# A change to a kernel

A Trainium2 kernel in Tile. Each change is traced through the code before it is run; then its result is given, and at the end why.

## The inputs

From the reference program:

~~~python
D_MODEL = 1024
BATCH = 1
SEQ = 512
DEPTH = 1
GRID_W = 64
CTX_LEN = 256
GLA_HEADS = 4
GLA_DK = 64
GLA_DV = 128
GLA_KEY = GLA_HEADS * GLA_DK
GLA_VAL = GLA_HEADS * GLA_DV
GLA_RANK = 16
GLA_CHUNK = 64
GATE_NORMALIZER = 16.0
POOL_WINDOWS = (2, 4, 8, 16)
POOL_GROUPS = 4
POOL_CH = 128
POOL_WIDTH = POOL_GROUPS * POOL_CH
N_BRANCHES = 2
N_EXPERTS = 16
D_EXPERT = 1024
EC_CAPACITY = 2
EPS = 1e-6
CTX_COLS = (GLA_KEY, GLA_VAL, GLA_RANK, GLA_RANK)
N_CTX_COLS = GLA_KEY + GLA_VAL + 2 * GLA_RANK
ALL_COLS = (N_CTX_COLS, GLA_KEY, GLA_VAL, POOL_WIDTH, N_BRANCHES * D_MODEL)
D_IN = N_CTX_COLS + GLA_KEY + GLA_VAL + POOL_WIDTH + N_BRANCHES * D_MODEL
DEPTH_2 = 2
HEAD_DIM = 64
ROPE_THETA = 10000.0
NORM_EPS = 1e-6
QUERY_BLOCK = 128
N_MEM = 256
SWA_HEADS = 8
SWA_KV_HEADS = 2
SWA_WINDOW = 128
NSA_HEADS = 8
NSA_KV_GROUPS = 2
NSA_CMP_BLOCK = 32
NSA_CMP_STRIDE = 16
NSA_SEL_BLOCK = 64
NSA_N_SEL = 16
NSA_WINDOW = 512
NSA_FORCE_BONUS = 1e4
MLA_HEADS = 8
N_BRANCH = 3
def setup_inputs(seed=0):
    out = dict(first_inputs(seed))
    for name, value in second_inputs(seed + 1).items():
        if name != "x":
            out[name + "_2"] = value
    return out
def setup_inputs(seed=0):
    import zlib
    import numpy as np
    out = dict(_drawn_inputs(seed))
    spreads = {}
    factors = {'ctx': 2.72,
     'c_ctx': 3.761,
     'norm1_g': 6.382,
     'norm2_g': 7.023,
     'b_decay': 6.935,
     'gla_norm_g': 8.0,
     'swa_sinks_2': 5.187,
     'nsa_pe_k_2': 8.0,
     'nsa_pe_v_2': 2.712,
     'mla_q_norm_2': 4.65,
     'mla_kv_norm_2': 2.802,
     'norm_xattn_2': 3.425}
    for name, (base, spread) in spreads.items():
        noise = np.random.default_rng([zlib.crc32(name.encode()), seed]).standard_normal(out[name].shape)
        drawn = base * np.exp(spread * noise) if base else spread * noise
        out[name] = jnp.asarray(drawn.astype(out[name].dtype))
    for name, factor in factors.items():
        out[name] = (out[name] * factor).astype(out[name].dtype)
    return out
~~~

## The kernel

This version passes the check below. Parts that the changes do not touch are left out, as marked.

~~~python
import concourse.bass as bass
import concourse.tile as tile
from concourse import mybir
F32 = mybir.dt.float32
F32R = mybir.dt.float32r
I32 = mybir.dt.int32
U8 = mybir.dt.uint8
AF = mybir.ActivationFunctionType
ALU = mybir.AluOpType
AX = mybir.AxisListType.X
P = 128
T = 512
NT = 4
CT = 256
D = 1024
ND = 8
EPS = 1e-6
NEG = -1e30
class Kern:
    def __init__(self, tc, a, out, probe=None):
        self.tc, self.nc, self.a, self.out = tc, tc.nc, a, out
        self.probe = probe or (lambda *args: None)
    def bank(self, tag, bufs):
        return self.psum.tile([P, 512], F32, tag=tag, name=tag, bufs=bufs)
    def hi_lo(self, src, hi, lo, scale=None):
        nc = self.nc
        if scale is None:
            nc.scalar.copy(hi, src)
            nc.vector.tensor_tensor(lo, src, hi.bitcast(F32), op=ALU.subtract)
        else:
            nc.scalar.activation(hi, src, AF.Copy, scale=scale)
            nc.vector.scalar_tensor_tensor(lo, src, scale, hi.bitcast(F32), op0=ALU.mult, op1=ALU.subtract)
    def wraw(self, src, r0, nk, c0, C):
        raw = self.wp.tile([P, self.WR], F32, tag="wr", name="wr", bufs=self.WRB)
        raw = raw[:, :nk * C].rearrange("p (k c) -> p k c", c=C)
        self.nc.sync.dma_start(raw, src[r0:r0 + nk * P, c0:c0 + C].rearrange("(k p) c -> p k c", p=P))
        return raw
    def wtiles(self, nk, C):
        hi = self.wp.tile([P, self.WR], F32R, tag="wh", name="wh", bufs=self.WHB)
        lo = self.wp.tile([P, self.WR], F32R, tag="wl", name="wl", bufs=self.WHB)
        return tuple(t[:, :nk * C].rearrange("p (k c) -> p k c", c=C) for t in (hi, lo))
    def wload(self, src, r0, nk, c0, C):
        raw = self.wraw(src, r0, nk, c0, C)
        hi, lo = self.wtiles(nk, C)
        self.hi_lo(raw, hi, lo)
        return hi, lo
    def mm3(self, ps, w, x, ks, start=True, stop=True):
        nc = self.nc
        n = len(ks)
        for i, (kw, kx) in enumerate(ks):
            nc.tensor.matmul(ps, w[0](kw), x[0](kx), start=start and i == 0, stop=False)
            nc.tensor.matmul(ps, w[0](kw), x[1](kx), start=False, stop=False)
            nc.tensor.matmul(ps, w[1](kw), x[0](kx), start=False, stop=stop and i == n - 1)
    def proj_T(self, ps, w, c, M, x, n0, N, nk, start=True, stop=True, k0=0):
        self.mm3(
            ps,
            tuple((lambda k, t=t: t[:, k, c:c + M]) for t in w),
            tuple((lambda k, t=t: t[:, k, n0:n0 + N]) for t in x),
            [(k, k0 + k) for k in range(nk)], start, stop,
        )
    def proj_tok(self, ps, w, c, C, x, n0, nk, start=True, stop=True, k0=0):
# ... lines 62 to 73 left out
        sq = self.sp.tile([P, 512], F32, tag="tm", name="sq", bufs=5)
        nc.scalar.activation(sq[:, :N], src, AF.Square)
        nc.vector.tensor_tensor(acc, acc, sq[:, :N], op=ALU.add)
    def rstd(self, acc, n, N, dst):
        nc = self.nc
        ps = self.bank(self.pst, 2)
        nc.tensor.matmul(ps[:, :N], self.ones, acc, start=True, stop=True)
        v, y, w = (self.tmp("rt")[:, :N] for _ in range(3))
        nc.vector.tensor_scalar(v, ps[:, :N], 1.0 / n, EPS, op0=ALU.mult, op1=ALU.add)
        nc.scalar.activation(y, v, AF.Ln)
        nc.scalar.activation(y, y, AF.Exp, scale=-0.5)
        nc.vector.tensor_tensor(w, y, y, op=ALU.mult)
        nc.vector.scalar_tensor_tensor(w, w, -0.5, v, op0=ALU.mult, op1=ALU.mult)
        nc.vector.scalar_tensor_tensor(dst, w, 1.5, y, op0=ALU.add, op1=ALU.mult)
    def load_T(self, src, ntok, dst):
        nc = self.nc
# ... lines 90 to 96 stand in the diff
        for k in range(ND):
            ps = self.bank("t", 2)
            for t in range(nt):
                nc.tensor.transpose(ps[:, t * P:(t + 1) * P], tms[t][:, k * P:(k + 1) * P], self.ident)
            (nc.scalar.copy if k % 2 else nc.vector.tensor_copy)(dst[:, k], ps[:, :ntok])
    def columns(self, name, parts):
        nc = self.nc
        n = sum(v.shape[0] // P for v in parts)
        rows = self.tmp("rows")[:, :P]
        cols = self.cst.tile([P, n], F32, name=name)
# ... lines 107 to 112 left out
        ps = self.bank(self.pst, 2)
# ... lines 114 to 116 left out
    def run(self):
        tc, nc, a = self.tc, self.nc, self.a
        with tc.tile_pool(name="cst", bufs=1) as self.cst:
            cst = self.cst
            self.pst = "t"
            self.xT = cst.tile([P, ND, T], F32, name="xT")
            self.ident = self.const("k_ident")
            self.ones = cst.tile([P, P], F32, name="ones")
            nc.vector.memset(self.ones, 1.0)
            self.block1()
            self.block2()
    def const(self, name, dt=F32, pool=None):
        src = self.a[name]
        t = (pool or self.cst).tile(list(src.shape), dt, name=name)
        self.nc.gpsimd.dma_start(t, src)
        return t
# ... lines 133 to 146 stand in the diff
        nc, a, sp = self.nc, self.a, self.sp
        cc = sp.tile([P, 2, ND], F32, name="cc")
        th = sp.tile([P, 2, ND], F32, name="cth")
        for i, n in enumerate(("c", "c_ctx")):
            nc.scalar.activation(th[:, i], self.c1[n], AF.Tanh, scale=0.5)
            nc.vector.scalar_tensor_tensor(cc[:, i], th[:, i], 1.0, self.c1[n], op0=ALU.add, op1=ALU.mult)
        nc.vector.tensor_scalar(cc, cc, 0.5, None, op0=ALU.mult)
        self.cc = cc
        row = self.cp.tile([2, 2048], F32, name="adarow")
        w = a["ada_w"][0]
# ... lines 157 to 163 stand in the diff
            nc.vector.tensor_copy(row[:, n * 512:(n + 1) * 512], ps[:2, :])
        ps = self.bank("t", 2)
        for m in range(16):
            nc.tensor.transpose(ps[:, 2 * m:2 * m + 2], row[:, m * P:(m + 1) * P], self.ident[:2, :2])
        ada = self.cst.tile([P, 2, 16], F32, name="ada01")
        b = self.c1["ada_b"][:, 0:16]
        for i in range(2):
            nc.vector.tensor_tensor(ada[:, i], ps[:, 0:32].rearrange("p (m i) -> p i m", i=2)[:, i], b, op=ALU.add)
        for i in range(2):
# ... lines 173 to 200 stand in the diff
        for k in range(ND):
            self.sq_acc(acc, x[:, k], k == 0, N)
        r = sp.tile([P, 512], F32, tag="rstd", name="rstd", bufs=1)[:, :N]
        self.rstd(acc, D, N, r)
        for k in range(ND):
            u = sp.tile([P, 512], F32, tag="tm", name="u", bufs=5)[:, :N]
            nc.vector.scalar_tensor_tensor(u, x[:, k], a[:, k:k + 1], r, op0=ALU.mult, op1=ALU.mult)
            nc.scalar.activation(hi[:, k], u, AF.Identity, bias=sh[:, k:k + 1])
            nc.vector.scalar_tensor_tensor(lo[:, k], u, sh[:, k:k + 1], hi[:, k].bitcast(F32), op0=ALU.add, op1=ALU.subtract)
    def mixer1(self):
        tc, nc, a, sp = self.tc, self.nc, self.a, self.sp
# ... lines 212 to 231 stand in the diff
                for x, o, N in both:
                    ps = self.bank("mm", 3)
                    self.proj_T(ps[:32, :N], w, 0, 32, x, 0, N, ND)
                    nc.vector.tensor_copy(rT[0:32, o:o + N], ps[:32, :N])
                for b in range(2):
                    w = self.wload(W, 0, ND, b * P, P)
                    for x, o, N in both:
                        ps = self.bank("mm", 3)
                        self.proj_T(ps[:, :N], w, 0, P, x, 0, N, ND)
                        for s in range(2):
                            src = ps[s * 64:s * 64 + 64, :N]
                            nc.scalar.copy(kd[2 * b + s][0:64, o:o + N], src)
                            nc.vector.tensor_copy(kd[2 * b + s][64:128, o:o + N], src)
                for c in range(2):
                    w = [self.wload(W, q * 512, 4, 256 + c * 256, 256) for q in range(2)]
                    for t in range(6):
                        x, n0 = (hx, t * P) if t < 4 else (hc, (t - 4) * P)
                        ps = self.bank("mm", 3)
                        for q in range(2):
                            self.proj_tok(ps[:, :256], w[q], 0, 256, x, n0, 4, start=q == 0, stop=q == 1, k0=4 * q)
# ... lines 252 to 291 stand in the diff
        W = a["w_in"][0]
        NC, NX = T // 64, CT // 64
        upb = gp.tile([33, 512], F32, name="upb")
# ... lines 295 to 298 left out
        tri = self.const("k_tri", pool=gp)
        smask = gp.tile([P, 2, T], U8, name="smask")
# ... lines 301 to 307 left out
            e = gp.tile([P, 512], F32, tag="E", name="e", bufs=2)
# ... lines 309 to 313 left out
        big = lambda tag, bufs=1: gp.tile([P, T], F32, tag=tag, name=tag, bufs=bufs)
        psq = None
        for h in range(4):
            b, s = divmod(h, 2)
            if s == 0:
                w = self.wload(W, 0, ND, 800 + b * P, P)
                psq = self.bank("mm", 3)
                self.proj_T(psq, w, 0, P, hx, 0, T, ND)
                qs = []
                for s2 in range(2):
                    qd = gp.tile([P, T], F32, tag="qd", name="qd", bufs=2)
                    src = psq[s2 * 64:s2 * 64 + 64, :]
                    nc.scalar.activation(qd[0:64, :], src, AF.Copy, scale=0.125)
                    nc.vector.tensor_scalar(qd[64:128, :], src, 0.125, None, op0=ALU.mult)
# ... lines 328 to 335 stand in the diff
                ps = self.bank("s", 2)
                for i in range(n):
                    t = o // P + i
                    for d in range(2):
# ... lines 340 to 346 stand in the diff
                c0 = o // 64
                for d, last in ((0, 63), (1, 0)):
                    r = slice(64 * d, 64 * d + 64)
                    nc.vector.tensor_copy(dec[r, c0:c0 + 2 * n], E3[r, :, last])
                if o == 0:
                    nc.vector.tensor_tensor(q1, qd, E, op=ALU.mult)
                    for d, mid in ((0, 31), (1, 32)):
                        r = slice(64 * d, 64 * d + 64)
                        nc.vector.tensor_tensor(M3[r], B3[r], B3[r, :, mid:mid + 1].to_broadcast([64, 2 * n, 64]), op=ALU.subtract)
                    E = big("E", 2)[:, :N]
                    nc.scalar.activation(E, M, AF.Exp)
                    nc.vector.tensor_tensor(q2, qd, E, op=ALU.mult)
# ... lines 359 to 365 stand in the diff
                    nc.vector.tensor_tensor(M3[r], B3[r, :, last:last + 1].to_broadcast([64, 2 * n, 64]), B3[r], op=ALU.subtract)
                E = big("E", 2)[:, :N]
                nc.scalar.activation(E, M, AF.Exp)
                nc.vector.tensor_tensor(k4[:, o:o + N], kd[h][:, o:o + N], E, op=ALU.mult)
            k4t = gp.tile([P, 6, P], F32, tag="k4t", name="k4t", bufs=1)
            for g, n in ((0, 4), (4, 2)):
                ps = self.bank("t", 2)
                for i in range(n):
                    nc.tensor.transpose(ps[:, i * P:(i + 1) * P], k4[:, (g + i) * P:(g + i + 1) * P], self.ident)
                (nc.scalar.copy if g else nc.vector.tensor_copy)(
                    k4t[:, g:g + n], ps[:, :n * P].rearrange("p (t c) -> p t c", c=P))
            kv = gp.tile([P, NC + NX, P], F32, tag="kv", name="kv", bufs=1)
            kv4 = kv.rearrange("p (t s) c -> p t s c", s=2)
            for t0, n in ((0, 4), (4, 2)):
                for s in range(2):
                    r = slice(64 * s, 64 * s + 64)
                    ps = self.bank("s", 2)
                    for i in range(n):
# ... lines 384 to 390 stand in the diff
            seq = []
            for d in range(2):
                r = slice(64 * d, 64 * d + 64)
                cn, xn = list(range(NC, NC + NX)), list(range(NC))
                if d:
                    cn, xn = cn[::-1], xn[::-1]
                one, src = [], kv[:, cn[0]]
                for n in cn[1:-1]:
                    one.append((Sc, src, n, r))
                    src = Sc
# ... lines 401 to 408 left out
            for d in range(2):
                ps = self.bank("s", 2)
                r = slice(64 * d, 64 * d + 64)
                for t in range(NT):
                    tt = slice(t * P, (t + 1) * P)
                    nc.tensor.matmul(ps[:, tt], k3[r, tt], q2[r, tt], start=True, stop=True)
                sc = big("A", 2)
# ... lines 416 to 418 left out
                    nc.vector.tensor_tensor(A, A, sc, op=ALU.add)
                else:
                    A = sc
# ... lines 422 to 428 stand in the diff
            for t in range(NT):
                tt = slice(t * P, (t + 1) * P)
                nc.tensor.matmul(ps[:, tt], vt[:, t, hc], A[:, tt], start=True, stop=True)
                for n in (2 * t, 2 * t + 1):
                    nc.tensor.matmul(ps[:, n * 64:n * 64 + 64], S[:, n], q1[:, n * 64:n * 64 + 64], start=False, stop=True,
                                     skip_group_check=True)
            o = big("o")
            nc.vector.tensor_copy(o, ps)
            self.probe(f"o{h}", o)
            acc = sp.tile([P, 512], F32, tag="tm", name="oacc", bufs=5)
            nc.scalar.activation(acc, o, AF.Square)
            r = sp.tile([P, 512], F32, tag="rstd", name="rstd", bufs=1)
            self.rstd(acc, P, T, r)
            nc.vector.scalar_tensor_tensor(o, o, self.c1["gla_norm_g"][:, 0:1], r, op0=ALU.mult, op1=ALU.mult)
# ... lines 443 to 497 stand in the diff
        E, CAP = 16, 64
        cst = self.cst
        xT = self.xT
        hh = [sp.tile([P, NT, D], F32R, name=f"hh{i}") for i in range(2)]
        oh = sp.tile([P, NT, E * CAP], F32R, name="oh")
        ohT = sp.tile([P, E // 2, T], F32R, name="ohT")
        wgt = sp.tile([CAP, E], F32, name="wgt")
        with tc.tile_pool(name="moe0", bufs=1) as mp, tc.tile_pool(name="psB", bufs=1, space=bass.MemoryType.PSUM) as self.psum:
# ... lines 506 to 511 left out
            acc = sp.tile([P, 512], F32, tag="acc", name="acc", bufs=1)
# ... lines 513 to 518 left out
                u = sp.tile([P, 512], F32, tag="tm", name="u", bufs=5)
# ... lines 520 to 575 left out
            for p in range(E // 2):
                ps = self.bank("s", 2)
                for t in range(NT):
                    nc.tensor.transpose(ps[:, t * P:(t + 1) * P], oh[:, t, p * P:(p + 1) * P].bitcast(F32), self.ident)
                (nc.scalar.copy if p % 2 else nc.vector.tensor_copy)(ohT[:, p], ps)
            ps = self.bank("t", 2)
            for e in range(E):
                for t in range(NT):
                    nc.tensor.matmul(ps[:CAP, e:e + 1], oh[:, t, e * CAP:(e + 1) * CAP].bitcast(F32), aff[:, t, e:e + 1],
                                     start=t == 0, stop=t == NT - 1)
            nc.vector.tensor_copy(wgt, ps[:CAP, :E])
# ... lines 587 to 618 stand in the diff
            def up(e):
                gps = product(a["w_gate_e"][0, e], lambda k: xg[e][:, k, :], "g")
                ups = product(a["w_up_e"][0, e], lambda k: xg[e][:, k, :], "u")
                psT = self.bank("x", 1)
# ... lines 623 to 629 stand in the diff
                    for i in range(4):
                        f = 4 * h + i
                        nc.tensor.transpose(psT[:, f * CAP:(f + 1) * CAP], g[:, i * P:(i + 1) * P], self.ident[:CAP, :CAP])
                t = mp.tile([P, ND, P], F32R, tag="aT", name="aT", bufs=2)
                self.hi_lo(psT.rearrange("p (k s) -> p k s", s=CAP), t[:, :, 0:CAP], t[:, :, CAP:P], scale=0.5)
# ... lines 635 to 648 left out
            def scatter(ps_):
                for k in range(ND):
# ... lines 651 to 654 left out
                            nc.tensor.matmul(ps, ys[p][i][:, k * P:(k + 1) * P], ohT[:, p, :], start=n == 0, stop=n == 2 * len(ps_) - 1)
                            n += 1
                    nc.vector.scalar_tensor_tensor(xT[:, k], ps, self.gt2[:, k:k + 1], xT[:, k], op0=ALU.mult, op1=ALU.add)
# ... lines 658 to 664 stand in the diff
                    down(e - 1)
                    if e % 4 == 0:
                        scatter([e // 2 - 2, e // 2 - 1])
        self.probe("x2T", xT)
    def unit(self, name, dt=F32R):
        return self.sp.tile([P, 512], dt, tag="un", name=name, bufs=self.NU)
    def tmp(self, name, dt=F32):
        return self.sp.tile([P, 512], dt, tag="tm", name=name, bufs=5)
    def block2(self):
        tc, nc, a = self.tc, self.nc, self.a
        self.WR, self.WRB, self.WHB, self.NU = 1024, 3, 2, 45
        self.pst = "pt"
        with (
            tc.tile_pool(name="cst2", bufs=1) as self.cst,
            tc.tile_pool(name="wp2", bufs=1) as self.wp,
            tc.tile_pool(name="b2", bufs=1) as self.sp,
            tc.tile_pool(name="dr2", bufs=1, space=bass.MemoryType.DRAM) as self.dram,
            tc.tile_pool(name="psD", bufs=1, space=bass.MemoryType.PSUM) as self.psum,
# ... lines 683 to 693 left out
    def constants2(self):
        nc, a, cst = self.nc, self.a, self.cst
        names = ["norm_mix_2", "norm_xattn_2", "norm_mem_2", "norm_ffn_2", "mla_q_norm_2", "mla_kv_norm_2"]
        parts = [a[n][l] for l in range(2) for n in names] + [a["norm_final_2"]]
        cols, off = self.columns("cols2", parts)
# ... lines 699 to 701 left out
        cols, off = self.columns("cols3", pes)
# ... lines 703 to 751 left out
    def norm_units(self, xs, g, n, N=512):
        nc = self.nc
        acc = self.sp.tile([P, 512], F32, tag="acc", name="acc", bufs=1)[:, :N]
# ... lines 755 to 765 left out
        hi, lo = [], []
# ... lines 767 to 774 left out
    def memory(self):
# ... lines 776 to 788 left out
        for i in range(4):
            m3 = ms[i].rearrange("p (k t) -> p k t", k=2)
            nc.vector.tensor_tensor(m3, m3, r.unsqueeze(1).to_broadcast([P, 2, 256]), op=ALU.mult)
            nc.sync.dma_start(self.memd[:, i], ms[i])
    def mmT(self, ps, w, c, M, x, ks, start=True, stop=True, w0=0):
# ... lines 794 to 800 left out
    def block128(self, src, c0, x, nk=ND, tag="mm"):
        w = self.wload(src, 0, nk, c0, P)
        ps = self.bank(tag, 2)
        self.mmT(ps, w, 0, P, x, range(nk))
        return ps
    def rope(self, ps, i, rows=P):
        nc = self.nc
        cos, sin, rot = self.rope_t[i]
        hi, lo = self.sp.tile([P, 512], F32R, tag="qn", name="qn", bufs=4), self.sp.tile([P, 512], F32R, tag="qn", name="qn", bufs=4)
        self.hi_lo(ps, hi, lo)
        pr = self.bank("pt", 2)
        nc.tensor.matmul(pr, rot, hi, start=True, stop=False)
        nc.tensor.matmul(pr, rot, lo, start=False, stop=True)
        t1, t2 = self.tmp("t1"), self.tmp("t2")
        nc.vector.tensor_tensor(t1, ps, cos, op=ALU.mult)
# ... lines 816 to 834 left out
    def v_stack(self, ps, nt=NT):
# ... lines 836 to 838 left out
        pt = self.bank("pt", 2)
# ... lines 840 to 849 left out
        return self.sp.tile([P, n], F32, tag=name, name=name, bufs=4)
    def ptile(self, name="p"):
        return self.sp.tile([P, 512], F32, tag="p", name=name, bufs=4)
    def flip(self, blocks):
        nc = self.nc
        n = len(blocks) * P
        pt = self.bank("pt", 2)
        for i, b in enumerate(blocks):
            nc.tensor.transpose(pt[:, i * P:(i + 1) * P], b, self.ident)
        hi = self.sp.tile([P, 512], F32R, tag="ph", name="ph", bufs=3)
        lo = self.sp.tile([P, 512], F32R, tag="pl", name="pl", bufs=3)
        self.hi_lo(pt[:, :n], hi[:, :n], lo[:, :n])
        return hi, lo
    def causal(self, passes, v, O, gate=None, start=True, stop=True):
# ... lines 864 to 866 left out
        for u in range(2):
            for t in (2 * u, 2 * u + 1):
                N = (t + 1) * P
# ... lines 870 to 874 left out
                pt = self.ptile()
# ... lines 876 to 881 left out
            for t in (2 * u, 2 * u + 1):
                N = (t + 1) * P
# ... lines 884 to 898 left out
    def windowed(self, q, k, v, O, h):
# ... lines 900 to 914 left out
        for t in range(NT):
            N = P if t == 0 else 256
# ... lines 917 to 922 left out
        for t in range(NT):
            N = P if t == 0 else 256
# ... lines 925 to 958 left out
        nc, a, xT, g = self.nc, self.a, self.xT, self.g2[l]
        W = a["w_in_2"][l]
        xs = [xT[:, k] for k in range(ND)]
        h = self.norm_units(xs, g["norm_mix_2"], D)
        xd = self.dram.tile([ND, P, 512], F32, name=f"xd{l}")
# ... lines 964 to 978 left out
        gate, kp = self.misc(W, h)
# ... lines 980 to 1022 left out
        gd = []
# ... lines 1024 to 1065 left out
        nc, xT = self.nc, self.xT
        W = self.a[("w_br_a_2", "w_br_b_2", "w_br_c_2")[b]][l]
# ... lines 1068 to 1085 left out
        raw = self.wp.tile([P, self.WR], F32, tag="wr", name="wr", bufs=self.WRB)[:, :512].rearrange("p (k c) -> p k c", c=64)
        for c0, c1, s0 in ((0, 32, 2712), (32, 56, 2048)):
# ... lines 1088 to 1091 left out
        ps = self.bank("mm", 2)
# ... lines 1093 to 1098 left out
        pt = self.bank("pt", 2)
        for i in range(NT):
            nc.tensor.transpose(pt[:, i * 24:(i + 1) * 24], f[32:56, i * P:(i + 1) * P], self.ident[32:56, 32:56])
        gate = self.sp.tile([P, NT, 24], F32, tag="ng", name="ng", bufs=1)
# ... lines 1103 to 1107 left out
        cos, sin, _ = self.rope_t[1]
# ... lines 1109 to 1116 left out
    def compress(self, l, W, h):
# ... lines 1118 to 1124 left out
        for i in range(2):
            ps = self.block128(W, 1280 + i * P, h)
            x = self.sp.tile([P, 528], F32, tag="cx", name="cx", bufs=1)
            for g in range(2):
                src = ps[64 * g:64 * g + 64, :].rearrange("p (m j) -> p j m", j=2)
# ... lines 1130 to 1134 left out
            w2 = self.sp.tile([64, 64], F32, tag="w2", name="w2", bufs=2)
# ... lines 1136 to 1140 left out
            th = self.sp.tile([64, 64], F32, tag="cth", name="cth", bufs=2)
# ... lines 1142 to 1159 left out
    def cmp_probs(self, ps, gate, gr):
        nc = self.nc
        B = [P, NT, 4, 32]
# ... lines 1163 to 1169 left out
        nc.vector.tensor_tensor(e3, e3, m.unsqueeze(2).to_broadcast([P, 16, 32]), op=ALU.subtract)
# ... lines 1171 to 1176 left out
        nc.vector.tensor_tensor(e3, e3, d.unsqueeze(2).to_broadcast([P, 16, 32]), op=ALU.mult)
        return e
    def mla_heads(self, l, h0, ql, kl, kp, out):
# ... lines 1180 to 1187 left out
        ps = self.bank("mm", 2)
# ... lines 1189 to 1196 left out
        for pp in range(2):
# ... lines 1198 to 1202 left out
        raw = self.wraw(a["mla_w_kv_b_2"][l], 0, 2, h0 * P, 512)
# ... lines 1204 to 1207 left out
        for pp in range(2):
# ... lines 1209 to 1226 left out
    def mem_kv(self, l):
        nc, a, g = self.nc, self.a, self.g2[l]["norm_mem_2"]
        W = a["w_xkv_2"][l]
# ... lines 1230 to 1242 left out
        for i in range(8):
# ... lines 1244 to 1249 left out
            else:
                f = self.tmp("xv")
                nc.scalar.copy(f[:, :256], ps[:, :256])
                pt = self.bank("pt", 2)
# ... lines 1254 to 1258 left out
    def cross(self, l, kv):
        nc, a, xT = self.nc, self.a, self.xT
# ... lines 1261 to 1263 left out
        for hd in range(4):
            q = self.unit("xq"), self.unit("xql")
            self.hi_lo(self.block128(a["w_xq_2"][l], hd * P, h), *q, scale=sc)
            kt, vt = kv[hd], kv[4 + hd]
            nm, den, rin = self.stats("nm"), self.stats("den"), self.stats("rin")
            p = []
            for u in range(2):
# ... lines 1271 to 1279 left out
                pt = self.ptile()
                for i in range(2):
                    t = 2 * u + i
                    cc = slice(i * 256, (i + 1) * 256)
                    nc.scalar.activation(pt[:, cc], s[:, cc], AF.Exp, bias=nm[:, t:t + 1], accum_out=den[:, t:t + 1])
                nc.vector.reciprocal(rin[:, c], den[:, c])
                for i in range(2):
                    t = 2 * u + i
                    cc = slice(i * 256, (i + 1) * 256)
# ... lines 1289 to 1304 left out
    def ffn(self, l):
        nc, a, xT = self.nc, self.a, self.xT
        F = 2816
        h = self.norm_units([xT[:, k] for k in range(ND)], self.g2[l]["norm_ffn_2"], D)
        W, Wd = a["w_gate_up_2"][l], a["w_down_2"][l]
# ... lines 1310 to 1330 left out
    def finish(self, x, g):
        nc, sp = self.nc, self.sp
        acc = sp.tile([P, 512], F32, tag="acc", name="acc", bufs=1)
# ... lines 1334 to 1347 left out
def constants():
    import numpy as np
    f = np.float32
    i = np.arange(P)
    same = (i[:, None] // 64) == (i[None, :] // 64)
    lo = i[:, None] <= i[None, :]
    tri = np.stack([same & lo, same & ~lo | np.eye(P, dtype=bool)], 1).astype(f) / f(16)
    smask = np.stack([same & lo, same & (i[:, None] >= i[None, :])], 1).astype(f)
    cnt = []
# ... lines 1357 to 1363 stand in the diff
    freq = np.zeros((P, 2), f)
    for n, dim in enumerate((64, 32)):
        half = dim // 2
# ... lines 1367 to 1373 left out
    q = np.arange(T).reshape(NT, P).T
    c = np.arange(32)
    cmask = np.where((c * 16 + 31 <= q[:, :, None]) & (c < 31), f(0), neg).astype(f)
    return {
        "k_mask": mask.astype(f),
        "k_rot": rot.reshape(P, 2 * P),
        "k_freq": freq,
        "k_cmask": cmask,
# ... lines 1382 to 1388 stand in the diff
def kernel(**inputs):
    import numpy as np
    import concourse.bacc as bacc
    from concourse.bass_utils import run_bass_kernel_spmd
    nc = bacc.Bacc("TRN2", target_bir_lowering=False, num_devices=1)
    arrays, aps = {}, {}
    for name, v in {**inputs, **constants()}.items():
        v = np.ascontiguousarray(v)
# ... lines 1397 to 1403 stand in the diff
~~~

## The check

Each version is built for the chip and then run in the instruction-level simulator with its race detector on. The run must end, and the outputs must be finite and agree with the reference within bounds. A version can fail by a data race, a semaphore race, a deadlock, NaN or inf, wrong values, a read of memory that it has not written, or a refusal by the build. The simulator fills memory that was never written with NaN and refuses most reads of bytes that still belong to an earlier tile. Tile gives a tile its slot at its first write; tiles of one tag take their slots in the order in which the code first writes them, while other ready work may be reordered; a deadlock over slots is found when the kernel is built. The race detector takes semaphore waits and drains, with what follows from them, as order. Queue order serves between TensorE's matmuls and transposes, except in the row-tile case below; on another engine it does not order a compute instruction's write after an earlier compute instruction's read, whatever the distance. It also counts as data races, when nothing orders them, two engines on one PSUM bank and 32-partition quadrant, reads included; two matmuls from different row tiles of one tiling mode into one bank and quadrant; and two Pool instructions in which different Q7 cores both read or both write the same 16 partitions, the cores being counted from each operand's start partition. A wait on an engine's compute instruction covers its earlier compute instructions. Most reads of SBUF or PSUM bytes last written under another tensor's name are refused, padding included.

## Change 1, to the kernel above

~~~diff
--- before.py
+++ after.py
@@ -90,7 +90,7 @@
         nt = ntok // P
         for t in range(nt):
             tm = self.cp.tile([P, D], F32, tag="tm", name="tm", bufs=4)
-            nc.gpsimd.dma_start(tm, src[t * P:(t + 1) * P, :])
+            nc.scalar.dma_start(tm, src[t * P:(t + 1) * P, :])
             if t == 0:
                 tms = []
             tms.append(tm)
@@ -133,14 +133,14 @@
     def block1(self):
         tc, nc, a = self.tc, self.nc, self.a
         self.WR, self.WRB, self.WHB = 1024, 3, 2
-        with tc.tile_pool(name="wp1", bufs=1) as self.wp, tc.tile_pool(name="b1", bufs=1) as self.sp:
+        with tc.tile_pool(name="wp1", bufs=1) as self.wp, tc.tile_pool(name="b1", bufs=1) as self.sp, tc.tile_pool(name="dr1", bufs=1, space=bass.MemoryType.DRAM) as self.dram:
             with tc.tile_pool(name="psA", bufs=1, space=bass.MemoryType.PSUM) as self.psum:
                 names = ["norm1_g", "norm2_g", "ada_b", "final_norm_g", "pool_scale", "gla_norm_g", "c", "c_ctx"]
                 flat = [a[n] if len(a[n].shape) == 1 else a[n][0] for n in names]
                 cols, off = self.columns("cols1", flat)
                 self.c1 = {n: cols[:, o:o + v.shape[0] // P] for n, o, v in zip(names, off, flat)}
                 self.mixer1()
-        self.WR, self.WRB, self.WHB = 2048, 2, 2
+        self.WR, self.WRB, self.WHB = 1024, 6, 4
         with tc.tile_pool(name="wpm", bufs=1) as self.wp, tc.tile_pool(name="moe", bufs=1) as self.sp:
             self.moe()
     def ada_first(self):
@@ -157,7 +157,11 @@
         for n in range(4):
             ps = self.bank("mm", 3)
             for q in range(4):
-                raw = self.wraw(w, q * 256, 2, n * 512, 512)
+                if q % 2:
+                    raw = self.wraw(w, q * 256, 2, n * 512, 512)
+                else:
+                    raw = self.cp.tile([P, 2, 512], F32, tag="aw", name="aw", bufs=3)
+                    nc.sync.dma_start(raw, w[q * 256:q * 256 + 256, n * 512:n * 512 + 512].rearrange("(k p) c -> p k c", p=P))
                 for i in range(2):
                     k = 2 * q + i
                     nc.tensor.matmul(ps[:2, :], cc[:, :, k], raw[:, i, :], start=k == 0, stop=k == ND - 1)
@@ -173,28 +177,32 @@
             s = ada[:, i, 8:16]
             nc.vector.scalar_tensor_tensor(s, s, 1.0, self.c1["norm1_g"], op0=ALU.add, op1=ALU.mult)
         return ada
-    def ada_rest(self, sp):
-        nc, a = self.nc, self.a
-        w = a["ada_w"][0]
+    def ada_part(self, n, sp):
+        nc = self.nc
+        w = self.a["ada_w"][0]
+        if n == 0:
+            self.ada = self.cst.tile([P, 32], F32, name="ada25")
+        acc = sp.tile([P, 512], F32, tag="adaacc", name="adaacc", bufs=1)
+        for q in range(4):
+            raw = sp.tile([P, 2, 512], F32, tag="aw", name="aw", bufs=3)
+            nc.sync.dma_start(raw, w[q * 256:q * 256 + 256, 2048 + n * 512:2560 + n * 512].rearrange("(k p) c -> p k c", p=P))
+            for i in range(2):
+                k = 2 * q + i
+                if k == 0:
+                    nc.vector.tensor_scalar(acc, raw[:, i, :], self.cc[:, 0, k:k + 1], None, op0=ALU.mult)
+                else:
+                    nc.vector.scalar_tensor_tensor(acc, raw[:, i, :], self.cc[:, 0, k:k + 1], acc, op0=ALU.mult, op1=ALU.add)
         ps = self.bank("t", 2)
-        for n in range(8):
-            acc = sp.tile([P, 512], F32, tag="yt", name="adaacc", bufs=3)
-            for q in range(4):
-                raw = self.wraw(w, q * 256, 2, 2048 + n * 512, 512)
-                for i in range(2):
-                    k = 2 * q + i
-                    if k == 0:
-                        nc.vector.tensor_scalar(acc, raw[:, i, :], self.cc[:, 0, k:k + 1], None, op0=ALU.mult)
-                    else:
-                        nc.vector.scalar_tensor_tensor(acc, raw[:, i, :], self.cc[:, 0, k:k + 1], acc, op0=ALU.mult, op1=ALU.add)
-            for m in range(4):
-                j = 4 * n + m
-                nc.tensor.matmul(ps[:, j:j + 1], acc[:, m * P:(m + 1) * P], self.ones[:, 0:1], start=True, stop=True)
-        ada = self.cst.tile([P, 32], F32, name="ada25")
-        nc.vector.tensor_tensor(ada, ps[:, 0:32], self.c1["ada_b"][:, 16:48], op=ALU.add)
-        self.gt1, self.sh2, self.gt2 = ada[:, 0:8], ada[:, 8:16], ada[:, 24:32]
-        self.a2 = ada[:, 16:24]
-        nc.vector.scalar_tensor_tensor(self.a2, self.a2, 1.0, self.c1["norm2_g"], op0=ALU.add, op1=ALU.mult)
+        for m in range(4):
+            nc.tensor.matmul(ps[:, m:m + 1], acc[:, m * P:(m + 1) * P], self.ones[:, 0:1], start=True, stop=True)
+        c = slice(4 * n, 4 * n + 4)
+        nc.vector.tensor_tensor(self.ada[:, c], ps[:, 0:4], self.c1["ada_b"][:, 16 + 4 * n:20 + 4 * n], op=ALU.add)
+        if n == 1:
+            self.gt1 = self.ada[:, 0:8]
+        if n == 7:
+            ada = self.ada
+            self.gt1, self.sh2, self.a2, self.gt2 = (ada[:, 8 * i:8 * i + 8] for i in range(4))
+            nc.vector.scalar_tensor_tensor(self.a2, self.a2, 1.0, self.c1["norm2_g"], op0=ALU.add, op1=ALU.mult)
     def modulated(self, x, N, a, sh, hi, lo):
         nc, sp = self.nc, self.sp
         acc = sp.tile([P, 512], F32, tag="acc", name="acc", bufs=1)[:, :N]
@@ -212,20 +220,25 @@
         hx = tuple(sp.tile([P, ND, T], F32R, name=f"hx{i}") for i in range(2))
         og = tuple(sp.tile([P, 4, T], F32R, name=f"og{i}") for i in range(2))
         W = a["w_in"][0]
+        self.xd = self.dram.tile([ND, P, T], F32, name="xd")
+        self.gd = [self.dram.tile([ND, P, T], F32, name=f"gd{j}") for j in range(2)]
+        vt = self.xT[:, 0:6]
         with tc.tile_pool(name="gla0", bufs=1) as gp:
             kd = [gp.tile([P, T + CT], F32, name=f"kd{h}") for h in range(4)]
-            vt = gp.tile([P, 6, 512], F32, name="vt")
             rT = gp.tile([33, T + CT], F32, name="rT")
             nc.vector.memset(rT[32:33, :], 1.0)
             with tc.tile_pool(name="b1c", bufs=1, side="right") as cp:
                 self.cp = cp
+                x = cp.tile([P, ND, T], F32, name="x")
                 cT = cp.tile([P, ND, CT], F32, name="cT")
                 hc = tuple(cp.tile([P, ND, CT], F32R, name=f"hc{i}") for i in range(2))
-                self.load_T(a["x"][0], T, self.xT)
+                self.load_T(a["x"][0], T, x)
                 self.load_T(a["ctx"][0], CT, cT)
                 ada = self.ada_first()
-                self.modulated(self.xT, T, ada[:, 0, 8:16], ada[:, 0, 0:8], *hx)
+                self.modulated(x, T, ada[:, 0, 8:16], ada[:, 0, 0:8], *hx)
                 self.modulated(cT, CT, ada[:, 1, 8:16], ada[:, 1, 0:8], *hc)
+                for k in range(ND):
+                    nc.gpsimd.dma_start(self.xd[k], x[:, k])
                 self.probe("h1", hx[0][:, 0].bitcast(F32))
                 both = ((hx, 0, T), (hc, T, CT))
                 w = self.wload(W, 0, ND, 768, 32)
@@ -252,40 +265,49 @@
                         (nc.scalar.copy if t % 2 else nc.vector.tensor_copy)(vt[:, t, c * 256:c * 256 + 256], ps[:, :256])
             with tc.tile_pool(name="gla", bufs=1) as gp:
                 self.gla(gp, hx, kd, vt, rT, og)
+                for c in range(ND):
+                    for j in range(2):
+                        w = self.wload(W, 0, ND, 2080 + j * D + c * P, P)
+                        ps = self.bank("mm", 3)
+                        self.proj_T(ps, w, 0, P, hx, 0, T, ND)
+                        g = self.gate_tile()
+                        nc.scalar.activation(g, ps, AF.Tanh, scale=0.5)
+                        nc.sync.dma_start(self.gd[j][c], g)
+                self.probe("free_gla", None)
         with tc.tile_pool(name="mo", bufs=1) as mo:
             pm = tuple(mo.tile([P, 4, T], F32R, name=f"pm{i}") for i in range(2))
             with tc.tile_pool(name="plp", bufs=1, side="right") as pp:
                 self.pool_branch(pp, hx, pm)
             self.mixer1_out(mo, hx, og, pm)
+    def gate_tile(self):
+        return self.sp.tile([P, T], F32, tag="gate", name="gate", bufs=3)
     def mixer1_out(self, sp, hx, og, pm):
         nc, a = self.nc, self.a
-        W = a["w_in"][0]
-        self.ada_rest(sp)
         y = tuple(sp.tile([P, ND, T], F32R, name=f"y{i}") for i in range(2))
         for c in range(ND):
-            gate = []
-            for j in range(2):
-                w = self.wload(W, 0, ND, 2080 + j * D + c * P, P)
-                ps = self.bank("mm", 3)
-                self.proj_T(ps, w, 0, P, hx, 0, T, ND)
-                g = sp.tile([P, T], F32, tag="gate", name="gate", bufs=4)
-                nc.scalar.activation(g, ps, AF.Tanh, scale=0.5)
-                gate.append(g)
+            if c % 2 == 0:
+                self.ada_part(c // 2, sp)
             ys = []
             for j, (ww, src) in enumerate((("w_gla_proj", og), ("w_pool_proj", pm))):
+                g = self.gate_tile()
+                nc.sync.dma_start(g, self.gd[j][c])
                 w = self.wload(a[ww][0], 0, 4, c * P, P)
                 ps = self.bank("mm", 3)
                 self.proj_T(ps, w, 0, P, src, 0, T, 4)
                 yt = sp.tile([P, T], F32, tag="yt", name="yt", bufs=3)
-                nc.vector.scalar_tensor_tensor(yt, gate[j], 1.0, ps, op0=ALU.add, op1=ALU.mult)
+                nc.vector.scalar_tensor_tensor(yt, g, 1.0, ps, op0=ALU.add, op1=ALU.mult)
                 ys.append(yt)
             nc.vector.tensor_tensor(ys[0], ys[0], ys[1], op=ALU.add)
             self.hi_lo(ys[0], y[0][:, c], y[1][:, c], scale=0.5)
         for j in range(ND):
+            if j % 2 == 0:
+                self.ada_part(4 + j // 2, sp)
             w = self.wload(a["w_out"][0], 0, ND, j * P, P)
             ps = self.bank("mm", 3)
             self.proj_T(ps, w, 0, P, y, 0, T, ND)
-            nc.vector.scalar_tensor_tensor(self.xT[:, j], ps, self.gt1[:, j:j + 1], self.xT[:, j], op0=ALU.mult, op1=ALU.add)
+            t = self.tmp("xo")
+            nc.sync.dma_start(t, self.xd[j])
+            nc.vector.scalar_tensor_tensor(self.xT[:, j], ps, self.gt1[:, j:j + 1], t, op0=ALU.mult, op1=ALU.add)
         self.probe("x1T", self.xT)
     def gla(self, gp, hx, kd, vt, rT, og):
         nc, a, sp = self.nc, self.a, self.sp
@@ -328,8 +350,8 @@
                     qs.append(qd)
             qd = qs[s]
             hc = slice(h * P, h * P + P)
-            q1, q2, k3 = big("q1", 2), big("q2"), big("k3")
-            k4 = gp.tile([P, T + CT], F32, tag="k4", name="k4", bufs=1)
+            q1, q2, k3 = big("q1", 2), big("q2", 2), big("k3", 2)
+            k4 = gp.tile([P, T + CT], F32, tag="k4", name="k4", bufs=2)
             dec = gp.tile([P, NC + NX], F32, tag="dec", name="dec", bufs=2)
             for o, n in ((0, NT), (T, 2)):
                 N = n * P
@@ -340,7 +362,7 @@
                         nc.tensor.matmul(
                             ps[64 * d:64 * d + 64, i * P:(i + 1) * P],
                             la[:, t, 256 * d + 64 * h:256 * d + 64 * h + 64], tri[:, d], start=True, stop=True)
-                B, E, M = big("B")[:, :N], big("E", 2)[:, :N], big("M")[:, :N]
+                B, E, M = big("B", 2)[:, :N], big("E", 2)[:, :N], big("M", 2)[:, :N]
                 nc.scalar.copy(B, ps[:, :N])
                 nc.scalar.activation(E, ps[:, :N], AF.Exp)
                 B3, E3, M3 = (x.rearrange("p (n c) -> p n c", c=64) for x in (B, E, M))
@@ -359,7 +381,7 @@
                     E = big("E", 2)[:, :N]
                     nc.scalar.activation(E, M, AF.Exp, scale=-1.0)
                     nc.vector.tensor_tensor(k3, kd[h][:, 0:T], E, op=ALU.mult)
-                    M = big("M")[:, :N]
+                    M = big("M", 2)[:, :N]
                     M3 = M.rearrange("p (n c) -> p n c", c=64)
                 for d, last in ((0, 63), (1, 0)):
                     r = slice(64 * d, 64 * d + 64)
@@ -384,7 +406,7 @@
                         nc.tensor.matmul(ps[:, i * P:(i + 1) * P], k4t[r, t0 + i, :], vt[r, t0 + i, hc], start=True, stop=True)
                     (nc.scalar.copy if s else nc.vector.tensor_copy)(
                         kv4[:, t0:t0 + n, s], ps[:, :n * P].rearrange("p (n c) -> p n c", c=P))
-            S = gp.tile([P, NC, P], F32, tag="S", name="S", bufs=1)
+            S = self.xT[:, 6:8].rearrange("p a (b c) -> p (a b) c", c=P)
             Sc = gp.tile([P, P], F32, tag="Sc", name="Sc", bufs=1)
             def step(dst, src, n, r):
                 nc.vector.scalar_tensor_tensor(dst[r], src[r], dec[r, n:n + 1], kv[r, n], op0=ALU.mult, op1=ALU.add)
@@ -422,7 +444,7 @@
             w = self.wload(W, 0, ND, 1056 + h * P, P)
             psg = self.bank("mm", 3)
             self.proj_T(psg, w, 0, P, hx, 0, T, ND)
-            th, sg = big("E", 2), big("sg")
+            th, sg = big("th"), big("sg", 4)
             nc.scalar.activation(th, psg, AF.Tanh, scale=0.5)
             nc.vector.scalar_tensor_tensor(sg, th, 1.0, psg, op0=ALU.add, op1=ALU.mult)
             ps = self.bank("pv", 1)
@@ -443,55 +465,41 @@
             nc.vector.tensor_tensor(o, o, sg, op=ALU.mult)
             self.hi_lo(o, og[0][:, h], og[1][:, h], scale=0.5)
     def pool_branch(self, pp, hx, pm):
-        nc, a, sp = self.nc, self.a, self.sp
+        nc, a = self.nc, self.a
         W = a["w_in"][0]
-        icnt = self.const("k_icnt", pool=pp)
-        RW, PD, PR = 8, 8, 8
-        cb = [pp.tile([P, RW, 64 + 2 * PD], F32, name=f"cb{i}") for i in range(2)]
-        rb = [pp.tile([P, RW + 2 * PR, 64], F32, name=f"rb{i}") for i in range(2)]
-        for g, win in enumerate((2, 4, 8, 16)):
+        rows, cols = self.const("k_prow", pool=pp), self.const("k_pcol", pool=pp)
+        for g in range(4):
+            box = pp.tile([P, NT, T], F32R, tag="box", name="box", bufs=1)
+            for t in range(NT):
+                nc.gpsimd.tensor_tensor(
+                    box[:, t].rearrange("p (r c) -> p r c", c=64),
+                    rows[:, g, t].unsqueeze(2).to_broadcast([P, 8, 64]),
+                    cols[:, g].unsqueeze(1).to_broadcast([P, 8, 64]), op=ALU.mult)
+            icnt = pp.tile([P, T], F32, tag="icnt", name="icnt", bufs=2)
+            nc.gpsimd.dma_start(icnt, a["k_icnt"][g:g + 1, :].to_broadcast([P, T]))
             w = self.wload(W, 0, ND, 1568 + g * P, P)
             ps = self.bank("mm", 3)
             self.proj_T(ps, w, 0, P, hx, 0, T, ND)
             u = pp.tile([P, T], F32, tag="u0", name="u0", bufs=2)
             nc.scalar.copy(u, ps)
-            u3 = u.rearrange("p (r c) -> p r c", c=64)
-            def doubling(bufs, ax, size, pad):
-                v = (lambda b, lo, hi: b[:, :, pad + lo:pad + hi]) if ax else (lambda b, lo, hi: b[:, pad + lo:pad + hi, :])
-                need, hw = [], win // 2
-                lo, hi = 0, size
-                while hw >= 1:
-                    need.append((hw, lo, hi))
-                    s = max(1, hw // 2)
-                    lo, hi = lo - s, hi + (s if hw > 1 else 0)
-                    hw //= 2
-                cur = 0
-                for hw, lo, hi in reversed(need):
-                    x, y = bufs[cur], bufs[1 - cur]
-                    if hw == 1:
-                        nc.gpsimd.tensor_tensor(v(y, lo, hi), v(x, lo - 1, hi - 1), v(x, lo, hi), op=ALU.add)
-                    else:
-                        s = hw // 2
-                        nc.gpsimd.tensor_tensor(v(y, lo, hi), v(x, lo - s, hi - s), v(x, lo + s, hi + s), op=ALU.add)
-                    cur = 1 - cur
-                return v(bufs[cur], 0, size)
-            nc.gpsimd.memset(cb[0], 0.0)
-            nc.vector.tensor_copy(cb[0][:, :, PD:PD + 64], u3)
-            s = doubling(cb, 1, 64, PD)
-            nc.gpsimd.memset(rb[0], 0.0)
-            nc.vector.tensor_copy(rb[0][:, PR:PR + RW, :], s)
-            s = doubling(rb, 0, RW, PR)
+            pt = self.bank("t", 2)
+            for t in range(NT):
+                nc.tensor.transpose(pt[:, t * P:(t + 1) * P], u[:, t * P:(t + 1) * P], self.ident)
+            ut = [pp.tile([P, T], F32R, tag=f"ut{i}", name="ut", bufs=1) for i in range(2)]
+            self.hi_lo(pt, *ut)
+            ps = self.bank("s", 2)
+            for t in range(NT):
+                for i in range(2):
+                    nc.tensor.matmul(ps, ut[i][:, t * P:(t + 1) * P], box[:, t], start=t + i == 0, stop=t == NT - 1 and i == 1)
             m = pp.tile([P, T], F32, tag="pmn", name="pmn", bufs=1)
-            m3 = m.rearrange("p (r c) -> p r c", c=64)
-            nc.vector.tensor_tensor(m3, s, icnt[:, g].rearrange("p (r c) -> p r c", c=64), op=ALU.mult)
+            nc.vector.tensor_tensor(m, ps, icnt, op=ALU.mult)
             nc.vector.tensor_tensor(m, m, u, op=ALU.subtract)
             self.probe(f"pool{g}", m)
-            mh = pp.tile([P, T], F32R, tag="mh", name="mh", bufs=1)
-            ml = pp.tile([P, T], F32R, tag="ml", name="ml", bufs=1)
-            self.hi_lo(m, mh, ml)
+            mh = [pp.tile([P, T], F32R, tag=f"mh{i}", name="mh", bufs=1) for i in range(2)]
+            self.hi_lo(m, *mh)
             wg = self.wload(a["pool_w"][0, g], 0, 1, 0, P)
             ps = self.bank("mm", 3)
-            self.mm3(ps, tuple((lambda k, t=t: t[:, 0, :]) for t in wg), ((lambda k: mh), (lambda k: ml)), [(0, 0)])
+            self.mm3(ps, tuple((lambda k, t=t: t[:, 0, :]) for t in wg), ((lambda k: mh[0]), (lambda k: mh[1])), [(0, 0)])
             self.hi_lo(ps, pm[0][:, g], pm[1][:, g], scale=self.c1["pool_scale"][:, g:g + 1])
     def moe(self):
         tc, nc, a, sp = self.tc, self.nc, self.a, self.sp
@@ -587,32 +595,41 @@
         with tc.tile_pool(name="moe1", bufs=1) as mp, tc.tile_pool(name="psC", bufs=1, space=bass.MemoryType.PSUM) as self.psum:
             xg = {}
             def gather(g):
-                t4 = mp.tile([P, 4, ND, P], F32R, tag="xg", name="xg", bufs=2)
+                t4 = [mp.tile([P, ND, P], F32R, tag="xg", name="xg", bufs=6) for _ in range(4)]
                 for k in range(ND):
                     for i in range(2):
                         ps = self.bank("x", 1)
                         for t in range(NT):
                             nc.tensor.matmul(ps[:, :256], hh[i][:, t, k * P:(k + 1) * P], oh[:, t, g * 256:(g + 1) * 256],
                                              start=t == 0, stop=t == NT - 1)
-                        (nc.scalar.copy if i else nc.vector.tensor_copy)(
-                            t4[:, :, k, i * CAP:(i + 1) * CAP], ps[:, :256].rearrange("p (e s) -> p e s", s=CAP))
+                        for j in range(4):
+                            (nc.scalar.copy if i else nc.vector.tensor_copy)(
+                                t4[j][:, k, i * CAP:(i + 1) * CAP], ps[:, j * CAP:(j + 1) * CAP])
                 for j in range(4):
-                    xg[4 * g + j] = t4[:, j]
+                    xg[4 * g + j] = t4[j]
             def product(src, x, tag):
                 pss = []
                 for h in range(2):
                     ps = self.bank(tag, 2)
-                    for q in range(2):
-                        w = self.wload(src, q * 512, 4, h * 512, 512)
-                        for k in range(4):
+                    for q in range(4):
+                        whole_words = q == 3
+                        w = self.wraw(src, q * 256, 2, h * 512, 512)
+                        if not whole_words:
+                            w2 = self.wtiles(2, 512)
+                            self.hi_lo(w, *w2)
+                        for k in range(2):
+                            last = q == 3 and k == 1
+                            if whole_words:
+                                nc.tensor.matmul(ps, x(2 * q + k).bitcast(F32), w[:, k, :], start=False, stop=last)
+                                continue
                             for i in range(2):
-                                nc.tensor.matmul(ps, x(4 * q + k), w[i][:, k, :], start=q + k + i == 0, stop=q == 1 and k == 3 and i == 1)
+                                nc.tensor.matmul(ps, x(2 * q + k), w2[i][:, k, :], start=q + k + i == 0, stop=last and i == 1)
                     pss.append(ps)
                 return pss
             def whole(ps, tag):
                 b = mp.tile([CAP, 512], F32, tag="half", name="half", bufs=2)
                 nc.scalar.copy(b, ps[64:128, :])
-                s = mp.tile([CAP, 512], F32, tag=tag, name=tag, bufs=2)
+                s = mp.tile([CAP, 512], F32, tag=tag, name=tag, bufs=2 if tag == "gs" else 1)
                 nc.vector.tensor_tensor(s, ps[0:64, :], b, op=ALU.add)
                 return s
             aTs, ys = {}, {}
@@ -623,7 +640,7 @@
                 for h in range(2):
                     g = whole(gps[h], "gs")
                     u = whole(ups[h], "us")
-                    th = mp.tile([CAP, 512], F32, tag="th", name="th", bufs=2)
+                    th = mp.tile([CAP, 512], F32, tag="th", name="th", bufs=1)
                     nc.scalar.activation(th, g, AF.Tanh, scale=0.5)
                     nc.vector.scalar_tensor_tensor(g, th, 1.0, g, op0=ALU.add, op1=ALU.mult)
                     nc.vector.tensor_tensor(g, g, u, op=ALU.mult)
@@ -658,7 +675,7 @@
             gather(0)
             for e in range(E + 1):
                 if e < E:
-                    if e % 4 == 1 and e + 3 < E:
+                    if e % 4 == 2 and e + 2 < E:
                         gather(e // 4 + 1)
                     up(e)
                 if e:
@@ -1357,7 +1374,15 @@
     for w in (2, 4, 8, 16):
         n = [np.minimum(np.arange(s) + w // 2, s) - np.maximum(np.arange(s) - w // 2, 0) for s in (8, 64)]
         cnt.append((n[0][:, None] * n[1][None, :]).reshape(-1))
-    icnt = np.broadcast_to((1.0 / np.stack(cnt)).astype(f), (P, 4, T))
+    icnt = (1.0 / np.stack(cnt)).astype(f)
+    prow, pcol = np.zeros((P, 4, NT, 8), f), np.zeros((P, 4, 64), f)
+    for g, w in enumerate((2, 4, 8, 16)):
+        for p in range(P):
+            for c in range(64):
+                pcol[p, g, c] = c - w // 2 <= p % 64 < c + w // 2
+            for t in range(NT):
+                for r in range(8):
+                    prow[p, g, t, r] = r - w // 2 <= 2 * t + p // 64 < r + w // 2
     neg = f(NEG)
     mask = np.concatenate([np.where(i[None, :] > i[:, None], f(0), neg), np.where(i[None, :] <= i[:, None], f(0), neg)], 1)
     rot = np.zeros((P, 2, P), f)
@@ -1382,7 +1407,9 @@
         "k_ident": np.eye(P, dtype=f),
         "k_tri": tri,
         "k_smask": smask,
-        "k_icnt": np.ascontiguousarray(icnt),
+        "k_icnt": icnt,
+        "k_prow": prow,
+        "k_pcol": pcol,
         "k_iota": np.tile(np.arange(1, 65, dtype=f), (P, 1)),
         "k_sut": (i[:, None] < i[None, :]).astype(f),
     }
@@ -1397,7 +1424,7 @@
         arrays[f"in_{name}"] = v
         aps[name] = nc.dram_tensor(f"in_{name}", v.shape, mybir.dt.from_np(v.dtype), kind="ExternalInput").ap()
     out = nc.dram_tensor("out_0", (1, T, D), F32, kind="ExternalOutput").ap()
-    with tile.TileContext(nc) as tc:
+    with tile.TileContext(nc, schedule_with_timeline_sim=True) as tc:
         Kern(tc, aps, out).run()
     r = run_bass_kernel_spmd(nc, [arrays], core_ids=[0])
     return r.results[0]["out_0"]
~~~

### Trace

1. The hunks in order.
   - `load_T` moves its loads to the scalar queue.
   - `block1` adds DRAM pool `dr1`. The expert stage goes from WR/WRB/WHB 2048/2/2 to 1024/6/4.
   - `ada_first` splits its raw loads between tag `wr` and a new tag `aw`.
   - `ada_rest` becomes `ada_part(n)`, called eight times.
   - `mixer1` puts `x` in `cp` and saves it to DRAM `xd`. `vt` becomes `xT[:, 0:6]`. The gates are computed after `gla` and stored in `gd`.
   - `mixer1_out` reloads the gates and `x`.
   - `gla` gets more buffers, and `S` becomes a view of `xT[:, 6:8]`.
   - `pool_branch` uses transposes and a box matmul.
   - In the MoE part, `xg` becomes six single-expert slots, the last weight quarter goes through an fp32 matmul, and `us` and `th` drop to one slot.
   - The constants and the scheduling option change.

2. `load_T`: both operands are a plain DRAM-to-SBUF copy, fp32 to fp32. The Trainium skill's DMA page allows plain copies issued from ACT. For T=512 there are four `tm` tiles and four slots. For CTX there are two tiles, after the transposes of the first set. This closes.

3. `ada_first`: q = 0, 2 take `aw` and q = 1, 3 take `wr`. Both are [128,2,512], and `raw[:, i, :]` is [128,512] either way. k = 2q+i runs 0 to 7, so start and stop fall on the same trips as before.

4. `ada_part` indices.
   - Calls at c = 0, 2, 4, 6 give n = 0 to 3. Calls at j = 0, 2, 4, 6 give n = 4 to 7.
   - Weight columns for n=0 are 2048..2560, and for n=7 5632..6144. Bias columns run 16..20 up to 44..48.
   - Is `gt1` complete before its use? It is `self.ada[:, 0:8]`, filled by n = 0 and n = 1 (c = 0 and 2), and first read at j = 0.
   - `a2` is columns 16:24, as before, and is scaled at n=7 after n = 4 and 5 wrote it.
   - Each call writes columns 0..3 of a fresh "t" bank by four finished matmuls and reads exactly 0:4. A later `start` clears flags, not data.

5. Does `x` survive to the residual? `nc.gpsimd.dma_start(self.xd[k], x[:, k])` runs for k = 0..7 while `cp` is open, so the release of `x` depends on these reads. `nc.sync.dma_start(t, self.xd[j])` reads a DRAM tile that Tile tracks, so the load waits for the store. Then `xT[:, j]` is written from `t`, not read. All eight rows are written.

6. `vt` and `S` share the tile `xT`.
   - `vt[:, t, ...]` is filled for t = 0..5 and c = 0, 1: 6 x 512 columns, all of rows 0..5.
   - `S` is rows 6..7, 1024 words, rearranged to 8 x 128, and NC = 8. The rows are disjoint.
   - Could head 1 overwrite `S` while head 0's `S[:, n]` matmuls read? The accesses are to one tile, whose write-after-read pairs Tile orders with semaphores.
   - `mixer1_out` writes `xT[:, 0]` after the last `vt` reader under the same tracking. The tensor name is `xT` throughout, so no bytes change owner.
   - The scan lines writing `S` are partly left out. The object has the same shape and indexing as the old tile.

7. Gates: 16 (c, j) pairs. `g` is written by ACT and read by the store to `gd[j][c]`. It is reloaded into the same tag of three slots, then read by VectorE. At c=0 two slots are in use, and the third trip takes the last one. The fourth waits for the first reader, which comes earlier in the code, so no cycle forms. The formula `(g+1)*ps` is the old one.

8. `gla` buffer counts: "M" is called twice, both with 2. "B" and "E" are consistent at 2. "th" is new, written by ACT before its read. `sg` has four slots and each is read in its own head.

9. `pool_branch` values.
   - Source token t*128+p has row 2t + p//64 and column p%64.
   - `prow` tests r - w/2 <= row < r + w/2, and `pcol` does the same for columns.
   - For w=2 an inner output sums rows r-1, r, matching `cnt`. At r=0 only row 0 remains and the count is 1.
   - `u` [channel, token] is transposed to [token, channel]. The matmul then contracts tokens with lhsT [128,128] and rhs `box[:, t]` [128,512], giving [channel, 512].
   - start is at t=i=0 and stop at t=3, i=1.

10. `pool_branch` legality.
    - Pool touches only SBUF: `rows`, `cols` and `box` all start at partition 0, so each core keeps its own partitions.
    - `icnt` repeats one DRAM row as a DMA source, and the Trainium skill's DMA page lets a source repeat.
    - VectorE's multiply has one PSUM input. Banks in `psA` are t 2, mm 3, s 2, pv 1 = 8.
    - Reuse of the single `box` waits on the previous group's matmuls.

11. Space around `plp`, in bytes: visible cst about 18048, wp1 28672, b1 69760 with `gate`, mo 69632 (pm, y, adaacc, aw, yt), plp 28160. The sum is 214272, against a nominal 208 KiB = 212992. Is it refused?
    - The passing MoE stage would resolve this if `tm`, `acc` and `rstd` lay in `moe`: cst 18048 + weights 49152 + moe 79936 + xg 32768 + half/gs/us/th 16384 + aT 8192 = 204480.
    - At least four live `ys` tiles of 4096 come on top, judging by `scatter` over two pairs and two parts. That would be 220864, and it built.
    - So either the real limit is higher or the pools are not reserved that way. No refusal follows from the printed lines. `moe0` cannot be summed.

12. MoE slots. Expert stage growth: weights +8192, xg -8192, us and th -4096.
    - Does `xg` deadlock? `gather(0)` takes four slots.
    - `gather(1)` at e=2 takes two free slots and those of experts 0 and 1, whose `up` came earlier.
    - `gather(2)` at e=6 needs the slots of 2..5, all read.
    - `gather(3)` at e=10 is alike. e=14 is excluded.
    - Experts 4, 8 and 12 are gathered before use.

13. `product`: q = 0..2 run hi and lo in F32R, with start only at q=k=i=0. q=3 multiplies `x(6)`, `x(7)` as fp32 by raw words, with stop at k=1. Both operands are fp32, so no operand mixes types, and the group stays in one bank. Columns 0:64 and 64:128 hold the hi and lo parts of the tokens, and `whole` adds them. The sum covers k = 0..7 once. `wtiles(2, 512)` uses exactly 1024 words.

14. Forecast: no race, uninitialised read, slot cycle or wrong index follows. The riskiest new access is `xT` serving as `vt`, `S` and then the residual output. `vt = self.xT[:, 0:6]`, disjoint from rows 6:8 in one tracked tile, closes it. The remaining doubt is the space total and the scheduler option, which the printed lines do not decide. The version is expected to pass.

Verdict before the run: it passes the check (chance of passing: 79 in 100).

### Result

The version was refused by the build.

~~~text
ValueError: Not enough space for pool "plp" with 27.5 kb per partition, max_allocated=0 in MemoryType.SB. There was 26.09375 kb per partition left
  Pool allocated at kernel.py:279
  line 1428, in kernel: Kern(tc, aps, out).run()
  line 119, in run: with tc.tile_pool(name="cst", bufs=1) as self.cst:
~~~

## Trying a fix

The build says that "plp" asks 27.5 kb (28160 bytes) per partition where 26.09375 kb (26720 bytes) were left, so 1440 bytes are missing. In `pool_branch` the change gives `rows` 512 bytes, `cols` 1024, `box` 8192, two `icnt` 4096, two `u0` 4096, `ut0` and `ut1` 4096, `pmn` 2048, `mh0` and `mh1` 4096: 28160. "mo" and "b1", with the new `aw`, `adaacc` and `gate` tiles, stay open beside it. Step 11 had this near-overrun, yet wrongly discounted it by a MoE sum resting on left-out lines. A repair must free at least 1440 bytes. One slot less of `icnt` frees 2048 in the refused pool itself: the tile is only loaded and read once per group, so the matmul plan, `box` and the other stages' buffers stay as changed.

~~~diff
--- before.py
+++ after.py
@@ -476,5 +476,5 @@
                     rows[:, g, t].unsqueeze(2).to_broadcast([P, 8, 64]),
                     cols[:, g].unsqueeze(1).to_broadcast([P, 8, 64]), op=ALU.mult)
-            icnt = pp.tile([P, T], F32, tag="icnt", name="icnt", bufs=2)
+            icnt = pp.tile([P, T], F32, tag="icnt", name="icnt", bufs=1)
             nc.gpsimd.dma_start(icnt, a["k_icnt"][g:g + 1, :].to_broadcast([P, T]))
             w = self.wload(W, 0, ND, 1568 + g * P, P)
~~~

"plp" falls to 26112 bytes, 25.5 kb, below the 26.09375 kb left. The next group's `icnt` load waits for the multiply of the group before, which needs nothing from that load, so no slot cycle forms. The MoE stage's main pools net 4096 bytes less than before, but `moe0` keeps left-out lines beside weights grown by 8192 bytes, so a second space refusal is the chief risk, followed by a fault the refusal hid. Chance of passing: 80 in 100.

The patched version passed the check.

The run confirms that one `icnt` slot less lets the build place "plp" and that no second fault lay behind the refusal; the patched version was not run on a chip. The patch cures the fault. It gives up one overlap: the next group's `icnt` load now waits for this group's multiply. `u0`, also 2048 bytes a slot, was another place to save, and opening the tiles of `mixer1_out` only after "plp" closes was a third. The saving at `u0` was not tested.

## Why change 1 failed

The deciding rule is that a pool takes its full size for its whole `with` scope, even for tiles first written after an inner pool closes. The refusal together with the nesting of `mo` around `plp` bears this out; the Trainium skill's SBUF page gives about 208 KiB of usable space per partition.

Before the change `mo` and `b1` were 6144 bytes smaller each and `plp` was 7680 larger. The open pools came to 209664 bytes by step 11's count, below about 208 KiB, and that room protected them. The change added a net 4608. The patch takes back 2048, for a sum of 212224.

On a chip. The build refuses this version, so no program exists and nothing reaches a chip.

The trace in hindsight. Step 11 found the place and overturned its own finding with "either the real limit is higher or the pools are not reserved that way". That rested on 79936 for `moe`, although `tm`, `acc` and `rstd` lie in `moe0`, and on "at least four live `ys` tiles of 4096", a guess about tiles whose allocation is not printed. A guessed total that contradicts a build condemns the guess, not the limit. The shortfall in the message exceeds the step's own excess by 160 bytes, so its sum was close.

Step 14's "which the printed lines do not decide" gave the space total too little weight: the sum by visible tiles already crossed the nominal limit, where the kernel before the change had stayed below it. The passing run bears out the deciding steps 6, 10 and 12 on tile sharing, `box` reuse and the `xg` slots.

To carry over. When a change adds tags or slots to a pool, or makes its tiles larger, and the pool is open together with others, sum every open pool at full size in bytes at the inner pool's opening. Do not discard an excess over the limit on the strength of an estimate containing unprinted tiles.
